# A change to a kernel

A Trainium2 kernel in raw Bass. Each change is traced through the code before it is run; then its result is given, and at the end why.

## The inputs

From the reference program:

~~~python
D_MODEL = 1024
BATCH = 1
SEQ = 256
DEPTH = 2
CHUNK = 64
N_META = 16
BLOCK = 128
N_MIXERS = 3
HEAD_DIM = 64
N_HEADS = D_MODEL // HEAD_DIM
N_KV_HEADS = 4
KV_GROUP = N_HEADS // N_KV_HEADS
KV_DIM = N_KV_HEADS * HEAD_DIM
WINDOW = 128
WINDOW_CHUNKS = WINDOW // CHUNK
ROPE_THETA = 10000.0
D_LRU = D_MODEL
LRU_BLOCK = 256
N_LRU_BLOCKS = D_LRU // LRU_BLOCK
CONV_WIDTH = 4
LRU_C = 8.0
D_FF = 2816
RMS_EPS = 1e-6
N_SB = len(range(0, DEPTH, N_MIXERS))
N_SWA = len(range(1, DEPTH, N_MIXERS))
N_LRU = len(range(2, DEPTH, N_MIXERS))
kernel_name = "hybrid_chunk_causal_sb_swa_rglru_macaron"
_drawn_inputs = setup_inputs
def setup_inputs(seed: int = 0) -> dict:
    key = jax.random.key(seed)
    ks = jax.random.split(key, 20)
    def nrm(k, shape, fan_in):
        return jax.random.normal(k, shape, jnp.float32) * fan_in ** -0.5
    u = jax.random.uniform(ks[18], (N_LRU, D_LRU), jnp.float32, minval=0.9, maxval=0.999)
    a_base = u ** (1.0 / LRU_C)
    lru_lambda = jnp.log(a_base) - jnp.log1p(-a_base)
    return {
        "x": jax.random.normal(ks[0], (BATCH, SEQ, D_MODEL), jnp.float32),
        "meta_tokens": jax.random.normal(ks[1], (N_META, D_MODEL), jnp.float32),
        "norm_g": 1.0 + 0.05 * jax.random.normal(ks[2], (DEPTH, 6, D_MODEL), jnp.float32),
        "ffn_w_gate": nrm(ks[3], (DEPTH, 2, D_MODEL, D_FF), D_MODEL),
        "ffn_w_up": nrm(ks[4], (DEPTH, 2, D_MODEL, D_FF), D_MODEL),
        "ffn_w_down": nrm(ks[5], (DEPTH, 2, D_FF, D_MODEL), D_FF),
        "sb_w_in": nrm(ks[6], (N_SB, D_MODEL, 3 * D_MODEL), D_MODEL),
        "sb_w_out": nrm(ks[7], (N_SB, D_MODEL, D_MODEL), D_MODEL),
        "swa_w_in": nrm(ks[8], (N_SWA, D_MODEL, D_MODEL + 2 * KV_DIM), D_MODEL),
        "swa_sinks": 0.5 * jax.random.normal(ks[9], (N_SWA, N_HEADS), jnp.float32),
        "swa_w_out": nrm(ks[10], (N_SWA, D_MODEL, D_MODEL), D_MODEL),
        "lru_w_in": nrm(ks[11], (N_LRU, D_MODEL, 2 * D_LRU), D_MODEL),
        "lru_conv_w": nrm(ks[12], (N_LRU, CONV_WIDTH, D_LRU), CONV_WIDTH),
        "lru_conv_b": 0.01 * jax.random.normal(ks[13], (N_LRU, D_LRU), jnp.float32),
        "lru_w_a": nrm(ks[14], (N_LRU, N_LRU_BLOCKS, LRU_BLOCK, LRU_BLOCK), LRU_BLOCK),
        "lru_b_a": 0.01 * jax.random.normal(ks[15], (N_LRU, D_LRU), jnp.float32),
        "lru_w_x": nrm(ks[16], (N_LRU, N_LRU_BLOCKS, LRU_BLOCK, LRU_BLOCK), LRU_BLOCK),
        "lru_b_x": 0.01 * jax.random.normal(ks[17], (N_LRU, D_LRU), jnp.float32),
        "lru_lambda": lru_lambda,
        "lru_w_out": nrm(ks[19], (N_LRU, D_LRU, D_MODEL), D_LRU),
    }
def setup_inputs(seed=0):
    import zlib
    import numpy as np
    out = dict(_drawn_inputs(seed))
    spreads = {}
    factors = {'swa_sinks': 8.0}
    for name, (base, spread) in spreads.items():
        noise = np.random.default_rng([zlib.crc32(name.encode()), seed]).standard_normal(out[name].shape)
        drawn = base * np.exp(spread * noise) if base else spread * noise
        out[name] = __import__('jax').numpy.asarray(drawn.astype(out[name].dtype))
    for name, factor in factors.items():
        out[name] = (out[name] * factor).astype(out[name].dtype)
    return out
~~~

## The kernel

This version passes the check below. Parts that the changes do not touch are left out, as marked.

~~~python
from contextlib import ExitStack
import numpy as np
import concourse.bass as bass
from concourse import mybir
P = 128
D = 1024
KT = D // P
SEQ = 256
META = 16
L = META + SEQ
DEPTH = 2
FF = 2816
HD = 64
NH = D // HD
NKV = 4
GROUP = NH // NKV
CHUNK = 64
THETA = 10000.0
EPS = 1e-6
SCALE = HD ** -0.5
HIDDEN = -1e30
PW = 2048
RAW_SLOTS = 2
SLOTS = 4
HALF = PW // 2
SB_KEY = [0, 128, L - P]
SB_Q0 = [0, 128, 256]
SB_COL = [16, 288, 0]
SB_W = 432
SB_PAD = P - 16
SW_TOKENS = [list(range(144)), list(range(META)) + list(range(80, L))]
SW_RUNS = [(0, 0, 144), (144, 0, META), (160, 80, 192)]
SW_KEYS = [len(t) for t in SW_TOKENS]
SW_COL = [0, 144]
SW_W = 352
SW_WIN = [(0, 0, 0), (0, 16, 112), (1, 0, 0), (1, 80, 48)]
SWA_PANELS = [4, 0, 1, 2, 3, 5]
SW_EXP, SW_LAG = 5, 8
CONST = {}
# ... lines 40 to 44 left out
CONST_W = _at
FEW = 2 * P
F32 = mybir.dt.float32
F32R = mybir.dt.float32r
ALU = mybir.AluOpType
ACT = mybir.ActivationFunctionType
AX = mybir.AxisListType
class Sub:
    def __init__(self, u, kind, g0, n_in, n_out, t_in, t_out):
        self.u, self.kind, self.g0, self.n_in, self.n_out = u, kind, g0, n_in, n_out
        self.layer, self.part = u // 3, u % 3
        self.pre = (self.layer * 6 + 2 * self.part) * KT
        self.post = self.pre + KT
        self.t_in, self.t_out = t_in, t_out
        self.factor = 1.0 if self.part == 1 else 0.5
        self.g_out = g0 + n_in
        self.end = g0 + n_in + n_out
def plan():
    subs, g = [], 0
    for u, (kind, n_in, n_out) in enumerate([("ffn", 22, 11), ("sb", 12, 4), ("ffn", 22, 11),
                                             ("ffn", 22, 11), ("swa", 6, 4), ("ffn", 22, 11)]):
        subs.append(Sub(u, kind, g, n_in, n_out, META if u == 5 else 0, META if u >= 4 else 0))
        g += n_in + n_out
    return subs, g
SUBS, PANELS = plan()
BANK_IN = [(0, 1), (2, 3), (4, 5), (6, 7)]
BANK_OUT = [4, 5, 6, 7, 0, 1, 2, 3]
BANK_POST, BANK_PRE = 6, 7
ROT_BANK = [4, 6, 4, 6, 4]
ROPE_AT = {0: 2, 3: 3, 6: 4}
HEAD = 3
def build(nc, x_in, meta_in, norm_g, w_gate, w_up, w_down, sb_w_in, sb_w_out,
          swa_w_in, swa_sinks, swa_w_out, const_in, out):
    ctx = ExitStack()
    with ctx:
        def sb(name, shape, dt=F32):
            return ctx.enter_context(nc.sbuf_tensor(name, shape, dt))
        def sem(name):
            return ctx.enter_context(nc.semaphore(name))
        ps = ctx.enter_context(nc.psum_tensor("ps", [P, 8, 512], F32))
# ... lines 85 to 91 left out
        fT = sb("fT", [P, KT, L])
        sq = sb("sq", [P, KT, L])
        gains = sb("gains", [P, DEPTH * 6 * KT])
        sinks = sb("sinks", [P, NH])
# ... lines 96 to 105 left out
        with ExitStack() as over:
            def ffn_sb(name, shape, dt=F32):
                return over.enter_context(nc.sbuf_tensor(name, shape, dt))
# ... lines 109 to 112 left out
        with ExitStack() as over:
            def mix_sb(name, shape, dt=F32):
                return over.enter_context(nc.sbuf_tensor(name, shape, dt))
# ... lines 116 to 119 left out
            sp = mix_sb("sp", [P, 2, SB_PAD + SB_W])
            w = mix_sb("w", [P, 3, SB_PAD + SB_W])
        with ExitStack() as over:
            def swa_sb(name, shape, dt=F32):
                return over.enter_context(nc.sbuf_tensor(name, shape, dt))
# ... lines 125 to 137 left out
            inv = swa_sb("inv", [P, 2, 2, GROUP])
        def cst(name, rows=P, a=0, b=None):
            lo, hi = CONST[name]
            return const[0:rows, lo + a:(hi if b is None else lo + b)]
        def spread(ap, n, t0):
            return ap[:, t0:L].unsqueeze(1).broadcast_to([P, n, L - t0])
        def x_rows(t):
            return t[:].rearrange("p a b -> p (a b)")[:, 0:2 * D].rearrange("p (a n) -> p a n", a=2)
        def meta_rows(t):
            return t[0:META].rearrange("p a b -> p (a b)")[:, 0:D]
# ... lines 148 to 157 left out
        x_turned = sem("x_turned")
# ... lines 159 to 164 left out
        f_sq = sem("f_sq")
        f_saved = sem("f_saved")
        f_saved2 = sem("f_saved2")
        f_acc = sem("f_acc")
        post_sum = sem("post_sum")
# ... lines 170 to 174 left out
        x_ready = sem("x_ready")
# ... lines 176 to 226 left out
        def steps(eng, n, body):
            if n >= 8:
                with eng.Fori(0, n // 4) as it:
                    for i in range(4):
                        body(i, it)
                rest = range(n // 4 * 4, n)
            else:
                rest = range(n)
            for i in rest:
                body(i, 0)
        def n_split(t):
            return min(t.n_out - 1, PANELS - t.g_out - SLOTS)
        block = ctx.enter_context(nc.Block())
        @block.sync
        def _(sp_eng):
            sp_eng.dma_start(x_rows(sq), x_in.rearrange("(a p) d -> p a d", p=P)).then_inc(x_landed, 16)
            def load(g, more, src):
                if g >= RAW_SLOTS:
                    sp_eng.wait_ge(lo_ready, 2 * (g - RAW_SLOTS + 1) + 2 * more)
                sp_eng.dma_start(raw[:, g % RAW_SLOTS, :].rearrange("p (k n) -> p k n", n=src.shape[-1]), src)\
                      .then_inc(raw_landed[g % RAW_SLOTS], 16)
            def columns(wt, i):
                return wt.rearrange("(k p) n -> p k n", p=P)[:, :, bass.ds(256 * i, 256)]
            def rows(wt, i):
                return wt.rearrange("(r c p) n -> p r c n", c=2, p=P)[:, bass.ds(i, 1)].rearrange(
                    "p r c n -> p (r c) n")
            def pairs(lo, n, body):
                with sp_eng.Fori(0, n // 2) as it:
                    for c in range(2):
                        body(lo + c, 2 * it, 2 * it + c)
                if n % 2:
                    body(lo + n - 1, 0, n - 1)
# ... lines 259 to 282 left out
            for n in range(4):
# ... lines 284 to 288 left out
                sp_eng.dma_start(out_v[a, :, 512 * half:512 * half + 512],
                                 x_rows(sq)[:, a, 512 * half:512 * half + 512]).then_inc(out_stored, 16)
            sp_eng.wait_ge(out_stored, 64)
        @block.gpsimd
        def _(pool):
            pool.wait_ge(proj_drained, 1)
            nc.gpsimd.memset(sp[:, :, 0:SB_PAD], 0.0).then_inc(pad_zero, 1)
            nc.gpsimd.memset(w[:, :, 0:SB_PAD], 0.0).then_inc(pad_zero, 1)
            pool.wait_ge(const_in_sem, 16)
            for b in range(5):
# ... lines 299 to 303 left out
                nc.gpsimd.tensor_tensor(rot_c[:], qkv[:, 2 * b:2 * b + 2, :],
                                        spread(cst("cos"), 2, 0), ALU.mult).then_inc(rc_ready, 1)
                if b == 2:
                    pool.wait_ge(proj_drained, drained_before[4] + 6)
# ... lines 308 to 316 left out
        def _(a):
            def conv_hi(g, it=0):
                if g >= PANELS:
                    return
                a.wait_ge(raw_landed[g % RAW_SLOTS], 16 * (g // RAW_SLOTS + 1) + 32 * it)
                if g >= SLOTS:
                    a.wait_ge(panel_done, g - SLOTS + 1 + 4 * it)
                for c in range(2):
                    part = slice(c * HALF, (c + 1) * HALF)
                    nc.scalar.copy(w_hi[:, g % SLOTS, part], raw[:, g % RAW_SLOTS, part]).then_inc(hi_ready, 1)
            def split_y(b):
                t0 = SUBS[b].t_in
                for d in range(KT):
                    a.wait_ge(x_ready, KT * b + d + 1)
                    nc.scalar.activation(y_hi[:, d, t0:L], xT[:, d, t0:L], ACT.Copy,
                                         scale=gains[:, SUBS[b].pre + d:SUBS[b].pre + d + 1]).then_inc(yh_ready, 1)
                    if b == 0 and d == 3:
                        conv_hi(0)
                if b == 0:
                    a.dma_start(const[:, FEW:CONST_W], const_in[:, FEW:CONST_W]).then_inc(const_in_sem, 16)
                    conv_hi(1)
                    conv_hi(2)
                for c in range(2):
                    nc.scalar.activation(fT[:, 4 * c:4 * c + 4, t0:L], xT[:, 4 * c:4 * c + 4, t0:L],
                                         ACT.Square).then_inc(x_sq, 1)
                conv_hi(SUBS[b].g0 + 3)
                a.wait_ge(pre_var, b + 1)
                nc.scalar.activation(pre_ln[:, t0:L], pre_ms[:, t0:L], ACT.Ln).then_inc(pre_log, 1)
                a.wait_ge(pre_log, b + 1)
                nc.scalar.activation(rms_inv[:, t0:L], pre_ln[:, t0:L], ACT.Exp, scale=-0.5).then_inc(rms_ready, 1)
                if SUBS[b].kind == "ffn":
                    nc.scalar.preload_act_table_set("silu_and_others")
            a.dma_start(const[:, 0:FEW], const_in[:, 0:FEW]).then_inc(few_landed, 16)
            a.dma_start(meta_rows(fT), meta_in).then_inc(x_landed, 16)
            a.dma_start(g_rows[:], norm_g.rearrange("l n (k p) -> (l n k) p", p=P)).then_inc(small_landed, 16)
            a.dma_start(s_row[:], swa_sinks).then_inc(small_landed, 16)
            nc.scalar.preload_act_table_set("natural_log_exp_and_others")
            a.wait_ge(small_T, 1)
            nc.scalar.copy(gains[:], ps[:, 7, 288:288 + 96]).then_inc(small_ready, 1)
            nc.scalar.copy(sinks[:], ps[:, 7, 384:384 + NH]).then_inc(small_ready, 1)
            a.wait_ge(small_ready, 2)
            split_y(0)
            for t in SUBS:
                if t.kind == "ffn":
                    base = pairs_before[t.u]
                    def in_step(i, it):
                        conv_hi(t.g0 + i + 4, it)
                        j = i // 2
                        if i % 2 == 0:
                            a.wait_ge(gate_ready, base + j + 1 + 2 * it)
                            nc.scalar.activation(act[:, j % 2, :, t.t_in:L], act[:, j % 2, :, t.t_in:L],
                                                 ACT.Silu).then_inc(silu_ready, 1)
                        else:
                            a.wait_ge(h_ready, base + j + 1 + 2 * it)
                            nc.scalar.copy(h_hi[:, bass.ds(2 * j + 4 * it, 2), t.t_in:L],
                                           hid[:, j % 2, :, t.t_in:L]).then_inc(hh_ready, 1)
                    steps(a, 22, in_step)
                elif t.kind == "sb":
                    steps(a, t.n_in, lambda i, it: conv_hi(t.g0 + i + 4, it))
                    for n in range(0, 6, 2):
                        a.wait_ge(v_turned, n + 1)
                        nc.scalar.copy(v_tok[:, n // 2, 0:512], ps[:, 2 + n, :]).then_inc(v_saved_a, 1)
                    for st in range(NH + 5):
# ... lines 380 to 382 left out
                        if 3 <= st < NH + 3:
                            h = st - 3
                            a.wait_ge(d_ready, h + 1)
                            nc.scalar.activation(w[:, h % 3, SB_PAD:], w[:, h % 3, SB_PAD:], ACT.Exp).then_inc(w_ready, 1)
                        if st < NH:
                            a.wait_ge(e_exp, st + 1)
# ... lines 389 to 405 left out
                    def exps(h):
                        gq, q = h // GROUP, h // GROUP % 2
                        if h % GROUP == 0:
                            a.wait_ge(snk_sum, gq + 1)
                            nc.scalar.activation(snk[:, q], snk[:, q], ACT.Exp).then_inc(snk_exp, 1)
                        for c in range(2):
                            k0, k1 = SW_COL[c], SW_COL[c] + SW_KEYS[c]
                            nc.scalar.activation(s[:, gq % 3, h % GROUP, k0:k1], s[:, gq % 3, h % GROUP, k0:k1],
                                                 ACT.Exp, bias=neg[:, q, c, h % GROUP:h % GROUP + 1],
                                                 accum_out=tot[:, q, c, h % GROUP:h % GROUP + 1]).then_inc(p_exp, 1)
                    def save_o(q):
                        a.wait_ge(o_done, NH + 2 * q + 2)
                        nc.scalar.copy(y_hi[:, q, META:L], ps[:, 6 + q % 2, 0:256]).then_inc(oh_ready, 1)
# ... lines 419 to 441 left out
                for n in range(3):
                    a.wait_ge(f_done, KT * k + 2 * n + 2)
                    b0 = BANK_OUT[2 * n]
                    nc.scalar.activation(sq[:, 2 * n:2 * n + 2, t0:L], ps[:, b0:b0 + 2, t0:L], ACT.Square)\
                        .then_inc(f_sq, 1)
                    nc.scalar.copy(fT[:, 2 * n:2 * n + 2, t0:L], ps[:, b0:b0 + 2, t0:L]).then_inc(f_saved, 1)
                for d in range(6, 8):
                    a.wait_ge(f_done, KT * k + d + 1)
                    nc.scalar.activation(sq[:, d, t0:L], ps[:, BANK_OUT[d], t0:L], ACT.Square).then_inc(f_sq, 1)
                a.wait_ge(post_var, k + 1)
                nc.scalar.activation(post_ln[:, t0:L], post_ms[:, t0:L], ACT.Ln,
# ... lines 453 to 457 left out
                else:
                    for n in range(0, 4, 2):
                        a.wait_ge(out_turned, n + 1)
                        nc.scalar.copy(x_rows(sq)[:, n // 2, 0:512], ps[:, n, :]).then_inc(out_a, 1)
        @block.vector
        def _(v):
            def conv_lo(g, it=0):
                if g >= PANELS:
                    return
                for c in range(2):
                    part = slice(c * HALF, (c + 1) * HALF)
                    v.wait_ge(hi_ready, 2 * g + c + 1 + 8 * it)
                    nc.vector.tensor_tensor(w_lo[:, g % SLOTS, part], raw[:, g % RAW_SLOTS, part],
                                            w_hi[:, g % SLOTS, part].bitcast(F32), ALU.subtract).then_inc(lo_ready, 1)
            def y_low(b, d):
                t0 = SUBS[b].t_in
                v.wait_ge(yh_ready, KT * b + d + 1)
                nc.vector.scalar_tensor_tensor(
                    out=y_lo[:, d, t0:L], in0=xT[:, d, t0:L],
                    scalar=gains[:, SUBS[b].pre + d:SUBS[b].pre + d + 1],
                    in1=y_hi[:, d, t0:L].bitcast(F32), op0=ALU.mult, op1=ALU.subtract).then_inc(yl_ready, 1)
            def pre_norm(b):
# ... lines 480 to 482 left out
                for n, m in enumerate((4, 2, 1)):
                    nc.vector.tensor_tensor(fT[:, 0:m, t0:L], fT[:, 0:m, t0:L], fT[:, m:2 * m, t0:L],
                                            ALU.add).then_inc(x_acc, 1)
                    v.wait_ge(x_acc, 3 * b + n + 1)
                conv_lo(t.g0 + 3)
                v.wait_ge(pre_sum, b + 1)
                nc.vector.tensor_scalar(pre_ms[:, t0:L], ps[:, BANK_PRE, t0:L], 1.0 / D, EPS,
                                        ALU.mult, ALU.add).then_inc(pre_var, 1)
                v.wait_ge(pre_var, b + 1)
                nc.vector.tensor_scalar(eps_ms[:, t0:L], pre_ms[:, t0:L], EPS, None, ALU.mult).then_inc(eps_ready, 1)
                v.wait_ge(eps_ready, b + 1)
                v.wait_ge(rms_ready, b + 1)
            for d in range(KT):
                v.wait_ge(x_turned, d + 1)
                nc.vector.tensor_copy(xT[:, d, :], ps[:, d, 0:L]).then_inc(x_ready, 1)
                if d == 0:
                    v.wait_ge(small_ready, 2)
                else:
                    y_low(0, d - 1)
                if d == 4:
                    conv_lo(0)
            y_low(0, KT - 1)
            conv_lo(1)
            conv_lo(2)
            pre_norm(0)
            for t in SUBS:
                if t.kind == "ffn":
                    base = pairs_before[t.u]
                    t0 = t.t_in
                    def in_step(i, it):
# ... lines 513 to 515 left out
                        if i % 2 == 0:
                            nc.vector.tensor_tensor(act[:, j % 2, :, t0:L], ps[:, b0:b0 + 2, t0:L],
                                                    spread(rms_inv, 2, t0), ALU.mult).then_inc(gate_ready, 1)
                            conv_lo(t.g0 + i + 4, it)
                        else:
                            v.wait_ge(silu_ready, base + j + 1 + 2 * it)
# ... lines 522 to 531 left out
                else:
                    def rope(b):
                        b0 = ROT_BANK[b]
                        v.wait_ge(rot_done, b + 1)
                        nc.vector.tensor_tensor(rot_s[:], ps[:, b0:b0 + 2, 0:L], spread(cst("sin"), 2, 0),
                                                ALU.mult).then_inc(rs_ready, 1)
                        v.wait_ge(rs_ready, b + 1)
                        v.wait_ge(rc_ready, b + 1)
                        nc.vector.tensor_tensor(qkv[:, 2 * b:2 * b + 2, :], rot_s[:], rot_c[:],
                                                ALU.add).then_inc(roped, 1)
                        v.wait_ge(roped, b + 1)
                    def drain(i, it):
                        b0 = BANK_IN[i % 4][0]
                        v.wait_ge(panel_done, t.g0 + i + 1 + 4 * it)
                        nc.vector.tensor_tensor(qkv[:, bass.ds(2 * i + 8 * it, 2), :], ps[:, b0:b0 + 2, 0:L],
                                                spread(rms_inv, 2, 0), ALU.mult).then_inc(proj_drained, 1)
                        if t.kind == "swa" and i == 3:
                            v.wait_ge(const_in_sem, 16)
                            rope(0)
                        if t.kind == "swa" and i == 4:
                            rope(1)
                        if t.kind == "sb" or i < 2:
                            conv_lo(t.g0 + i + 4, it)
                        elif i == 3:
                            conv_lo(t.g0 + 6)
                            conv_lo(t.g0 + 7)
                    steps(v, t.n_in, drain)
                if t.kind == "sb":
                    v.wait_ge(const_in_sem, 16)
                    for st in range(NH + 6):
                        if st == 2:
# ... lines 563 to 566 left out
                        if st < NH:
# ... lines 568 to 570 left out
                            nc.vector.scalar_tensor_tensor(out=z[:, st % 4], in0=ps[:, st % 2, 0:SB_W],
                                                           scalar=SCALE, in1=cst("mask_sb"), op0=ALU.mult,
                                                           op1=ALU.add).then_inc(z_ready, 1)
                            v.wait_ge(z_ready, st + 1)
                            if st >= 2:
# ... lines 576 to 579 left out
                        if 1 <= st < NH + 1:
# ... lines 581 to 584 left out
                            nc.vector.scalar_tensor_tensor(out=sp[:, h % 2, SB_PAD:], in0=z[:, h % 4], scalar=0.0,
                                                           in1=e[:, h % 2], op0=ALU.max,
                                                           op1=ALU.add).then_inc(sp_ready, 1)
                        if 3 <= st < NH + 3:
                            h = st - 3
# ... lines 590 to 599 left out
                elif t.kind == "swa":
                    v.wait_ge(const_in_sem, 16)
                    def mask_scores(h):
                        gq = h // GROUP
                        v.wait_ge(s_done, h + 1)
                        if gq >= 3:
                            v.wait_ge(pt_done, GROUP * (gq - 2))
                        nc.vector.scalar_tensor_tensor(out=s[:, gq % 3, h % GROUP], in0=ps[:, h % 4, 0:SW_W],
                                                       scalar=SCALE, in1=cst("mask_sw"), op0=ALU.mult,
                                                       op1=ALU.add).then_inc(s_ready, 1)
                    def maxima(gq, half):
                        q, hs = gq % 2, slice(2 * half, 2 * half + 2)
                        v.wait_ge(s_ready, GROUP * gq + 2 * half + 2)
                        for c in range(2):
                            nc.vector.tensor_reduce(top[:, q, c, hs],
                                                    s[:, gq % 3, hs, SW_COL[c]:SW_COL[c] + SW_KEYS[c]],
                                                    AX.X, ALU.max).then_inc(stat, 1)
                    def sink_maxima(gq):
                        q = gq % 2
                        v.wait_ge(stat, 5 * gq + 4)
                        sk = sinks[:, GROUP * gq:GROUP * gq + GROUP].unsqueeze(1).broadcast_to([P, 2, GROUP])
                        nc.vector.tensor_tensor(top[:, q], top[:, q], sk, ALU.max).then_inc(stat, 1)
                        v.wait_ge(stat, 5 * gq + 5)
                        nc.vector.tensor_scalar(neg[:, q], top[:, q], -1.0, None, ALU.mult).then_inc(top_ready, 1)
                        v.wait_ge(top_ready, gq + 1)
                        nc.vector.tensor_tensor(snk[:, q], neg[:, q], sk, ALU.add).then_inc(snk_sum, 1)
                    def normalise(gq, half):
                        q, hs = gq % 2, slice(2 * half, 2 * half + 2)
# ... lines 628 to 639 left out
                    def save_o(q):
                        v.wait_ge(oh_ready, 8 + q + 1)
                        nc.vector.tensor_tensor(y_lo[:, q, META:L], ps[:, 6 + q % 2, 0:256],
                                                y_hi[:, q, META:L].bitcast(F32), ALU.subtract).then_inc(ol_ready, 1)
                    for st in range(NH + SW_LAG + 3):
                        if st in ROPE_AT:
                            rope(ROPE_AT[st])
                        if st < NH:
                            mask_scores(st)
                        if st % GROUP == 2 and st < NH:
                            maxima(st // GROUP, 0)
                        if st % GROUP == 0 and 1 <= st // GROUP <= NKV:
                            maxima(st // GROUP - 1, 1)
                            sink_maxima(st // GROUP - 1)
                        if st % GROUP == 3 and 1 <= st // GROUP <= NKV:
                            normalise(st // GROUP - 1, 0)
                        if st % GROUP == 1 and 2 <= st // GROUP <= NKV + 1:
                            normalise(st // GROUP - 2, 1)
                        h = st - SW_LAG
                        if h >= 3 and (h - 3) % 2 == 0 and (h - 3) // 2 < NH // 2:
                            save_o((h - 3) // 2)
                    conv_lo(t.g_out + 2)
                    conv_lo(t.g_out + 3)
                steps(v, n_split(t), lambda i, it: conv_lo(t.g_out + i + 4, it))
                k, t0 = t.u, t.t_out
                v.wait_ge(f_sq, 5 * k + 2)
                nc.vector.tensor_tensor(sq[:, 0:2, t0:L], sq[:, 0:2, t0:L], sq[:, 2:4, t0:L],
                                        ALU.add).then_inc(f_acc, 1)
                v.wait_ge(f_acc, 2 * k + 1)
                nc.vector.tensor_tensor(sq[:, 0, t0:L], sq[:, 0, t0:L], sq[:, 1, t0:L], ALU.add).then_inc(f_acc, 1)
                for d in range(6, 8):
                    v.wait_ge(f_sq, 5 * k + d - 2)
                    nc.vector.tensor_copy(fT[:, d, t0:L], ps[:, BANK_OUT[d], t0:L]).then_inc(f_saved2, 1)
                v.wait_ge(post_sum, k + 1)
                if t.kind == "ffn":
                    nc.vector.scalar_tensor_tensor(out=post_ms[:, t0:L], in0=ps[:, BANK_POST, t0:L],
                                                   scalar=1.0 / D, in1=eps_ms[:, t0:L], op0=ALU.mult,
                                                   op1=ALU.add).then_inc(post_var, 1)
                else:
                    nc.vector.tensor_scalar(post_ms[:, t0:L], ps[:, BANK_POST, t0:L], 1.0 / D, EPS,
                                            ALU.mult, ALU.add).then_inc(post_var, 1)
                v.wait_ge(post_ready, k + 1)
                v.wait_ge(f_saved, 3 * k + 3)
                v.wait_ge(f_saved2, 2 * k + 2)
                def u_of(d):
                    if d < KT:
                        if d >= 2:
                            v.wait_ge(x_ready, KT * (k + 1) + d - 1)
                        nc.vector.tensor_tensor(scaled[:, d % 2, t0:L], fT[:, d, t0:L], post_f[:, t0:L],
                                                ALU.mult).then_inc(u_ready, 1)
                u_of(0)
                for d in range(KT):
                    u_of(d + 1)
                    v.wait_ge(u_ready, KT * k + d + 1)
                    nc.vector.scalar_tensor_tensor(out=xT[:, d, t0:L], in0=scaled[:, d % 2, t0:L],
                                                   scalar=gains[:, t.post + d:t.post + d + 1],
                                                   in1=xT[:, d, t0:L], op0=ALU.mult,
                                                   op1=ALU.add).then_inc(x_ready, 1)
                    if t.u < 5 and d >= 1:
                        y_low(t.u + 1, d - 1)
                if t.u < 5:
                    y_low(t.u + 1, KT - 1)
                    pre_norm(t.u + 1)
                else:
                    for n in range(1, 4, 2):
                        v.wait_ge(out_turned, n + 1)
                        nc.vector.tensor_copy(x_rows(sq)[:, n // 2, 512:1024], ps[:, n, :]).then_inc(out_d, 1)
        @block.tensor
        def _(pe):
            def three(dst, slot, col, yh, yl, first, last):
                pc = slice(col, col + P)
                nc.tensor.matmul(dst, w_lo[:, slot, pc], yh, start=first, stop=False)
                nc.tensor.matmul(dst, w_hi[:, slot, pc], yh, start=False, stop=False)
                return nc.tensor.matmul(dst, w_hi[:, slot, pc], yl, start=False, stop=last)
            pe.wait_ge(few_landed, 16)
            pe.wait_ge(x_landed, 32)
            for d in range(KT):
                if d == 2:
                    pe.wait_ge(small_landed, 32)
                    nc.tensor.transpose(ps[:, 7, 288:288 + 96], g_rows[:], cst("ident", 96, 0, 96))
                    nc.tensor.matmul(ps[:, 7, 384:384 + NH], cst("ones", 1), s_row[:], start=True, stop=True)\
                        .then_inc(small_T, 1)
                if d == 7:
                    pe.wait_ge(small_ready, 2)
                nc.tensor.transpose(ps[:, d, 0:META], meta_rows(fT)[:, P * d:P * d + P], cst("ident", META, 0, META))
                for c in range(2):
                    mm = nc.tensor.transpose(ps[:, d, META + P * c:META + P * c + P],
                                             x_rows(sq)[:, c, P * d:P * d + P], cst("ident"))
                mm.then_inc(x_turned, 1)
            for t in SUBS:
                t0 = t.t_in
                head = HEAD if t.u else 1
                for k in range(KT):
                    if k == KT - 1 and t.u:
                        pe.wait_ge(x_acc, 3 * t.u + 3)
                        nc.tensor.matmul(ps[:, BANK_PRE, t0:L], cst("ones"), fT[:, 0, t0:L],
                                         start=True, stop=True).then_inc(pre_sum, 1)
                    pe.wait_ge(yh_ready, KT * t.u + k + 1)
                    if k < KT - 1:
                        for i in range(head):
                            g = t.g0 + i
                            if k in (0, 4):
                                pe.wait_ge(lo_ready, 2 * g + 1 + k // 4)
                            for c in range(2):
                                dst = ps[:, BANK_IN[i][c], t0:L]
                                pc = slice(256 * k + P * c, 256 * k + P * c + P)
                                nc.tensor.matmul(dst, w_lo[:, g % SLOTS, pc], y_hi[:, k, t0:L],
                                                 start=(k == 0), stop=False)
                                nc.tensor.matmul(dst, w_hi[:, g % SLOTS, pc], y_hi[:, k, t0:L],
                                                 start=False, stop=False)
                        pe.wait_ge(yl_ready, KT * t.u + k + 1)
                        for i in range(head):
                            g = t.g0 + i
                            for c in range(2):
                                pc = slice(256 * k + P * c, 256 * k + P * c + P)
                                nc.tensor.matmul(ps[:, BANK_IN[i][c], t0:L], w_hi[:, g % SLOTS, pc],
                                                 y_lo[:, k, t0:L], start=False, stop=False)
                    else:
                        pe.wait_ge(yl_ready, KT * t.u + k + 1)
# ... lines 759 to 764 left out
                def in_panel(i, it):
                    g = t.g0 + i
                    pe.wait_ge(lo_ready, 2 * g + 2 + 8 * it)
                    if i < 3:
                        pass
                    elif i == 3:
                        pe.wait_ge(pre_var, t.u + 1)
                    elif t.kind == "ffn":
                        done, n = (gate_ready, h_ready)[i % 2], pairs_before[t.u] + (i - 4) // 2 + 1
                        pe.wait_ge(done, n + 2 * it)
                    else:
                        pe.wait_ge(proj_drained, drained_before[t.u] + i - 3 + 4 * it)
                    for c in range(2):
                        for k in range(KT):
                            mm = three(ps[:, BANK_IN[i % 4][c], t0:L], g % SLOTS, 256 * k + P * c,
                                       y_hi[:, k, t0:L], y_lo[:, k, t0:L], k == 0, k == KT - 1)
                    mm.then_inc(panel_done, 1)
                def rotate(b):
                    if b == 0:
                        pe.wait_ge(const_in_sem, 16)
                    pe.wait_ge(proj_drained, drained_before[4] + (3, 4, 4, 4, 5)[b])
                    if b >= 2:
                        pe.wait_ge(rs_ready, b - 1)
                    for c in range(2):
                        mm = nc.tensor.matmul(ps[:, ROT_BANK[b] + c, 0:L], cst("rot"), qkv[:, 2 * b + c, :],
                                              start=True, stop=True)
                    mm.then_inc(rot_done, 1)
                for i in range(head, 3):
                    in_panel(i, 0)
                if t.u == 0:
                    pe.wait_ge(x_acc, 3)
                    nc.tensor.matmul(ps[:, BANK_PRE, t0:L], cst("ones"), fT[:, 0, t0:L],
                                     start=True, stop=True).then_inc(pre_sum, 1)
                in_panel(3, 0)
                if t.kind == "swa":
                    rotate(0)
                    in_panel(4, 0)
                    rotate(1)
                    in_panel(5, 0)
                else:
                    steps(pe, t.n_in - 4, lambda i, it: in_panel(i + 4, it))
                if t.kind == "sb":
                    qd = drained_before[t.u]
                    def scores(h):
                        r = slice(HD * (h % 2), HD * (h % 2) + HD)
                        if h >= 2:
                            pe.wait_ge(z_ready, h - 1)
                        for n in (2, 0, 1):
                            k0, width = SB_KEY[n], max(L - SB_Q0[n], P)
                            queries = qkv[r, h // 2:h // 2 + 2, :].rearrange("p a t -> p (a t)")
                            mm = nc.tensor.matmul(ps[:, h % 2, SB_COL[n]:SB_COL[n] + width],
                                                  qkv[r, KT + h // 2, k0:k0 + P],
                                                  queries[:, SB_Q0[n]:SB_Q0[n] + width], start=True, stop=True)
                        mm.then_inc(z_done, 1)
                    def running_sums(h):
                        pe.wait_ge(sp_ready, h + 1)
                        if h >= 2:
                            pe.wait_ge(d_ready, h - 1)
                        else:
                            pe.wait_ge(v_saved_a, 1)
                            pe.wait_ge(v_saved_d, 1)
                        for n, m in ((2, 2), (0, 0), (0, 1), (0, 2), (1, 1), (1, 2)):
                            at, src = SB_COL[n] + SB_Q0[m] - SB_Q0[n], SB_PAD + SB_COL[m]
                            back = SB_PAD if m == 2 and n < 2 else 0
                            width = max(L - SB_Q0[m], P) - back
                            mm = nc.tensor.matmul(ps[:, 2 + h % 2, at - back:at + width],
                                                  cst("tri" if m == n else "ones"),
                                                  sp[:, h % 2, src - back:src + width],
                                                  start=(m == n), stop=(m == 2), skip_group_check=True)
                        mm.then_inc(c_done, 1)
                    def values(h):
                        pe.wait_ge(w_ready, h + 1)
                        q = h // 2
                        if h == 0:
                            pe.wait_ge(v_saved_a, 3)
                            pe.wait_ge(v_saved_d, 3)
                        if q >= 2:
                            pe.wait_ge(ol_ready, q - 1)
                        r = slice(HD * (h % 2), HD * (h % 2) + HD)
                        for n in range(3):
                            back = SB_PAD if n == 2 else 0
                            src = SB_PAD + SB_COL[n]
                            mm = nc.tensor.matmul(ps[r, 4 + q % 2, SB_Q0[n] - back:L],
                                                  v_tok[:, n, HD * h:HD * h + HD],
                                                  w[:, h % 3, src - back:src + L - SB_Q0[n]],
                                                  start=(n == 0), stop=(n == 2), skip_group_check=True)
                        mm.then_inc(o_done, 1)
                    pe.wait_ge(const_in_sem, 16)
# ... lines 853 to 869 left out
                elif t.kind == "swa":
                    def scores(h):
                        r = slice(HD * (h % 2), HD * (h % 2) + HD)
                        kv = h // GROUP
                        if h % 4 == 0:
                            pe.wait_ge(roped, 2 + h // 4)
                            pe.wait_ge(kd_ready, 12)
                        if h >= 4:
                            pe.wait_ge(s_ready, h - 3)
                        for c in range(2):
                            mm = nc.tensor.matmul(ps[:, h % 4, SW_COL[c]:SW_COL[c] + SW_KEYS[c]],
                                                  qkv[r, 2 + h // 2, META + P * c:META + P * c + P],
                                                  kd[r, kv, SW_COL[c]:SW_COL[c] + SW_KEYS[c]], start=True, stop=True)
                        mm.then_inc(s_done, 1)
                    def turn(h):
                        pr = s[:, h // GROUP % 3, h % GROUP]
                        pe.wait_ge(p_ready, 2 * h + 2)
                        if h >= 2:
                            pe.wait_ge(pt_saved, h - 1)
                        elif h == 0:
                            pe.wait_ge(rs_ready, 5)
                        for n, (c, k0, _) in enumerate(SW_WIN):
                            mm = nc.tensor.transpose(ps[:, 4 + h % 2, P * n:P * n + P],
                                                     pr[:, SW_COL[c] + k0:SW_COL[c] + k0 + P], cst("ident"))
                        mm.then_inc(pt_done, 1)
                    def values(h):
                        q = h // 2
                        r = slice(HD * (h % 2), HD * (h % 2) + HD)
                        vc = slice(HD * (h // GROUP), HD * (h // GROUP) + HD)
                        pe.wait_ge(pt_saved, h + 1)
                        if h == 0:
                            pe.wait_ge(v_saved_a, 5)
                        if q >= 2:
                            pe.wait_ge(ol_ready, 8 + q - 1)
                        for n, (c, _, zero) in enumerate(SW_WIN):
                            mm = nc.tensor.matmul(ps[r, 6 + q % 2, P * c:P * c + P], vt[:, n, vc],
                                                  p_t[:, h % 2, P * n:P * n + P], start=(zero == 0),
                                                  stop=(zero > 0))
                        mm.then_inc(o_done, 1)
                    def turn_v():
                        pe.wait_ge(win_ready, 4)
                        pe.wait_ge(rs_ready, 4)
                        for n in range(4):
                            for c in range(2):
                                at = 256 * (n % 2) + P * c
                                mm = nc.tensor.transpose(ps[:, 6 + n // 2, at:at + P], v_win[:, c, n, :], cst("ident"))
                            if n % 2:
                                mm.then_inc(v_turned, 1)
                    rotate(2)
                    rotate(3)
                    pe.wait_ge(proj_drained, drained_before[4] + 6)
                    for st in range(NH + SW_LAG + 1):
                        if st < NH:
                            scores(st)
                        if st == 2:
                            rotate(4)
                        if st == 4:
                            turn_v()
                        if 0 <= st - SW_LAG < NH:
                            turn(st - SW_LAG)
                        if st - SW_LAG >= 1:
                            values(st - SW_LAG - 1)
                t0 = t.t_out
                src_hi, src_lo = (h_hi, h_lo) if t.kind == "ffn" else (y_hi, y_lo)
                def out_panel(i, it, first=False, last=False):
                    g = t.g_out + i
                    pe.wait_ge(lo_ready, 2 * g + 2 + 8 * it)
                    if t.kind == "ffn":
                        pe.wait_ge(hl_ready, pairs_before[t.u] + i + 1 + 4 * it)
                    elif first:
                        pe.wait_ge(ol_ready, 8 if t.kind == "sb" else 16)
                    for d in range(KT):
                        if first and t.kind == "ffn" and d % 2 == 0:
                            pe.wait_ge((gate_ready, h_ready)[d // 2 % 2], pairs_before[t.u] + 10 + d // 4)
                        for c in range(2):
                            mm = three(ps[:, BANK_OUT[d], t0:L], g % SLOTS, D * c + P * d,
                                       src_hi[:, 2 * i + c + 8 * it, t0:L], src_lo[:, 2 * i + c + 8 * it, t0:L],
                                       first and c == 0, last and c == 1)
                        if last:
                            mm.then_inc(f_done, 1)
                            if d == 6:
                                post_sums(0, 4)
                    if last:
                        post_sums(5, 6, 7)
                    else:
                        mm.then_inc(panel_done, 1)
                def post_sums(*tiles):
                    for d in tiles:
                        if d == 0:
                            pe.wait_ge(f_acc, 2 * t.u + 2)
                            pe.wait_ge(f_saved, 3 * t.u + 2)
                        else:
                            pe.wait_ge(f_sq, 5 * t.u + (3 if d < 6 else d - 2))
                        mm = nc.tensor.matmul(ps[:, BANK_POST, t0:L], cst("ones"), sq[:, d, t0:L],
                                              start=(d == 0), stop=(d == 7))
                        if d == 5:
                            mm.then_inc(panel_done, 1)
                    if d == 7:
                        mm.then_inc(post_sum, 1)
                out_panel(0, 0, first=True)
                steps(pe, t.n_out - 2, lambda i, it: out_panel(i + 1, it))
                out_panel(t.n_out - 1, 0, last=True)
            for n in range(4):
                for c in range(4):
                    d = 4 * (n % 2) + c
                    pe.wait_ge(x_ready, KT * 6 + d + 1)
                    mm = nc.tensor.transpose(ps[:, n, P * c:P * c + P],
                                             xT[:, d, META + P * (n // 2):META + P * (n // 2) + P], cst("ident"))
                mm.then_inc(out_turned, 1)
_INS = ["x", "meta_tokens", "norm_g", "ffn_w_gate", "ffn_w_up", "ffn_w_down", "sb_w_in", "sb_w_out",
# ... lines 980 to 982 left out
    def part(name):
        lo, hi = CONST[name]
        return c[:, lo:hi]
# ... lines 986 to 1007 left out
def kernel(**inputs):
# ... lines 1009 to 1014 left out
    for name in _INS:
        a = _np.ascontiguousarray(inputs[name])
        arrays[f"in_{name}_dram"] = a
        args.append(nc.dram_tensor(f"in_{name}_dram", a.shape, _mybir.dt.from_np(a.dtype), kind="ExternalInput").ap())
    c = constants()
    arrays["const_dram"] = c
    args.append(nc.dram_tensor("const_dram", c.shape, F32, kind="ExternalInput").ap())
    args.append(nc.dram_tensor("out_0_dram", (1, SEQ, D), F32, kind="ExternalOutput").ap())
# ... lines 1023 to 1027 left out
~~~

## The check

Each version is built for the chip and then run in the instruction-level simulator with its race detector on. The run must end, and the outputs must be finite and agree with the reference within bounds. A version can fail by a data race, a semaphore race, a deadlock, NaN or inf, wrong values, a read of memory that it has not written, or a refusal by the build. The simulator fills memory that was never written with NaN and refuses most reads of bytes that still belong to an earlier tile.

## Change 1, to the kernel above

~~~diff
--- before.py
+++ after.py
@@ -71,7 +71,7 @@
 BANK_OUT = [4, 5, 6, 7, 0, 1, 2, 3]
 BANK_POST, BANK_PRE = 6, 7
 ROT_BANK = [4, 6, 4, 6, 4]
-ROPE_AT = {0: 2, 3: 3, 6: 4}
+ROPE_AT = {2: 3, 5: 4}
 HEAD = 3
 def build(nc, x_in, meta_in, norm_g, w_gate, w_up, w_down, sb_w_in, sb_w_out,
           swa_w_in, swa_sinks, swa_w_out, const_in, out):
@@ -330,8 +330,6 @@
                     a.wait_ge(x_ready, KT * b + d + 1)
                     nc.scalar.activation(y_hi[:, d, t0:L], xT[:, d, t0:L], ACT.Copy,
                                          scale=gains[:, SUBS[b].pre + d:SUBS[b].pre + d + 1]).then_inc(yh_ready, 1)
-                    if b == 0 and d == 3:
-                        conv_hi(0)
                 if b == 0:
                     a.dma_start(const[:, FEW:CONST_W], const_in[:, FEW:CONST_W]).then_inc(const_in_sem, 16)
                     conv_hi(1)
@@ -351,6 +349,7 @@
             a.dma_start(g_rows[:], norm_g.rearrange("l n (k p) -> (l n k) p", p=P)).then_inc(small_landed, 16)
             a.dma_start(s_row[:], swa_sinks).then_inc(small_landed, 16)
             nc.scalar.preload_act_table_set("natural_log_exp_and_others")
+            conv_hi(0)
             a.wait_ge(small_T, 1)
             nc.scalar.copy(gains[:], ps[:, 7, 288:288 + 96]).then_inc(small_ready, 1)
             nc.scalar.copy(sinks[:], ps[:, 7, 384:384 + NH]).then_inc(small_ready, 1)
@@ -492,6 +491,7 @@
                 nc.vector.tensor_scalar(eps_ms[:, t0:L], pre_ms[:, t0:L], EPS, None, ALU.mult).then_inc(eps_ready, 1)
                 v.wait_ge(eps_ready, b + 1)
                 v.wait_ge(rms_ready, b + 1)
+            conv_lo(0)
             for d in range(KT):
                 v.wait_ge(x_turned, d + 1)
                 nc.vector.tensor_copy(xT[:, d, :], ps[:, d, 0:L]).then_inc(x_ready, 1)
@@ -499,8 +499,6 @@
                     v.wait_ge(small_ready, 2)
                 else:
                     y_low(0, d - 1)
-                if d == 4:
-                    conv_lo(0)
             y_low(0, KT - 1)
             conv_lo(1)
             conv_lo(2)
@@ -550,6 +548,7 @@
                             rope(0)
                         if t.kind == "swa" and i == 4:
                             rope(1)
+                            rope(2)
                         if t.kind == "sb" or i < 2:
                             conv_lo(t.g0 + i + 4, it)
                         elif i == 3:
@@ -665,7 +664,11 @@
                 v.wait_ge(f_sq, 5 * k + 2)
                 nc.vector.tensor_tensor(sq[:, 0:2, t0:L], sq[:, 0:2, t0:L], sq[:, 2:4, t0:L],
                                         ALU.add).then_inc(f_acc, 1)
-                v.wait_ge(f_acc, 2 * k + 1)
+                v.wait_ge(f_acc, 3 * k + 1)
+                v.wait_ge(f_sq, 5 * k + 3)
+                nc.vector.tensor_tensor(sq[:, 0:2, t0:L], sq[:, 0:2, t0:L], sq[:, 4:6, t0:L],
+                                        ALU.add).then_inc(f_acc, 1)
+                v.wait_ge(f_acc, 3 * k + 2)
                 nc.vector.tensor_tensor(sq[:, 0, t0:L], sq[:, 0, t0:L], sq[:, 1, t0:L], ALU.add).then_inc(f_acc, 1)
                 for d in range(6, 8):
                     v.wait_ge(f_sq, 5 * k + d - 2)
@@ -689,13 +692,16 @@
                                                 ALU.mult).then_inc(u_ready, 1)
                 u_of(0)
                 for d in range(KT):
-                    u_of(d + 1)
+                    if d > 0:
+                        u_of(d + 1)
                     v.wait_ge(u_ready, KT * k + d + 1)
                     nc.vector.scalar_tensor_tensor(out=xT[:, d, t0:L], in0=scaled[:, d % 2, t0:L],
                                                    scalar=gains[:, t.post + d:t.post + d + 1],
                                                    in1=xT[:, d, t0:L], op0=ALU.mult,
                                                    op1=ALU.add).then_inc(x_ready, 1)
-                    if t.u < 5 and d >= 1:
+                    if d == 0:
+                        u_of(1)
+                    elif t.u < 5:
                         y_low(t.u + 1, d - 1)
                 if t.u < 5:
                     y_low(t.u + 1, KT - 1)
@@ -800,6 +806,7 @@
                     rotate(0)
                     in_panel(4, 0)
                     rotate(1)
+                    rotate(2)
                     in_panel(5, 0)
                 else:
                     steps(pe, t.n_in - 4, lambda i, it: in_panel(i + 4, it))
@@ -823,14 +830,17 @@
                         else:
                             pe.wait_ge(v_saved_a, 1)
                             pe.wait_ge(v_saved_d, 1)
-                        for n, m in ((2, 2), (0, 0), (0, 1), (0, 2), (1, 1), (1, 2)):
-                            at, src = SB_COL[n] + SB_Q0[m] - SB_Q0[n], SB_PAD + SB_COL[m]
-                            back = SB_PAD if m == 2 and n < 2 else 0
-                            width = max(L - SB_Q0[m], P) - back
-                            mm = nc.tensor.matmul(ps[:, 2 + h % 2, at - back:at + width],
-                                                  cst("tri" if m == n else "ones"),
-                                                  sp[:, h % 2, src - back:src + width],
-                                                  start=(m == n), stop=(m == 2), skip_group_check=True)
+                        c, keys = ps[:, 2 + h % 2, :], sp[:, h % 2, SB_PAD:]
+                        for n, m in ((2, 2), (0, 0), (0, 1), (1, 1)):
+                            at, width = SB_COL[n] + SB_Q0[m] - SB_Q0[n], max(L - SB_Q0[m], P)
+                            nc.tensor.matmul(c[:, at:at + width], cst("tri" if m == n else "ones"),
+                                             keys[:, SB_COL[m]:SB_COL[m] + width],
+                                             start=(m == n), stop=(n == m == 2), skip_group_check=True)
+                        at = SB_COL[0] + 208
+                        dst = c[:, at:at + 2 * (L - P)].rearrange("p (a b) -> p a b", a=2)[:, :, 0:64]
+                        last = sp[:, h % 2, SB_PAD - 48:SB_PAD + 16].unsqueeze(1).broadcast_to([P, 2, 64])
+                        mm = nc.tensor.matmul(dst, cst("ones"), last, start=False, stop=True,
+                                              skip_group_check=True)
                         mm.then_inc(c_done, 1)
                     def values(h):
                         pe.wait_ge(w_ready, h + 1)
@@ -915,14 +925,12 @@
                                 mm = nc.tensor.transpose(ps[:, 6 + n // 2, at:at + P], v_win[:, c, n, :], cst("ident"))
                             if n % 2:
                                 mm.then_inc(v_turned, 1)
-                    rotate(2)
                     rotate(3)
+                    rotate(4)
                     pe.wait_ge(proj_drained, drained_before[4] + 6)
                     for st in range(NH + SW_LAG + 1):
                         if st < NH:
                             scores(st)
-                        if st == 2:
-                            rotate(4)
                         if st == 4:
                             turn_v()
                         if 0 <= st - SW_LAG < NH:
@@ -947,25 +955,22 @@
                                        first and c == 0, last and c == 1)
                         if last:
                             mm.then_inc(f_done, 1)
-                            if d == 6:
-                                post_sums(0, 4)
                     if last:
-                        post_sums(5, 6, 7)
+                        post_sums()
                     else:
                         mm.then_inc(panel_done, 1)
-                def post_sums(*tiles):
-                    for d in tiles:
+                def post_sums():
+                    for d in (0, 6, 7):
                         if d == 0:
-                            pe.wait_ge(f_acc, 2 * t.u + 2)
+                            pe.wait_ge(f_acc, 3 * t.u + 3)
                             pe.wait_ge(f_saved, 3 * t.u + 2)
                         else:
-                            pe.wait_ge(f_sq, 5 * t.u + (3 if d < 6 else d - 2))
+                            pe.wait_ge(f_sq, 5 * t.u + d - 2)
                         mm = nc.tensor.matmul(ps[:, BANK_POST, t0:L], cst("ones"), sq[:, d, t0:L],
                                               start=(d == 0), stop=(d == 7))
-                        if d == 5:
+                        if d == 0:
                             mm.then_inc(panel_done, 1)
-                    if d == 7:
-                        mm.then_inc(post_sum, 1)
+                    mm.then_inc(post_sum, 1)
                 out_panel(0, 0, first=True)
                 steps(pe, t.n_out - 2, lambda i, it: out_panel(i + 1, it))
                 out_panel(t.n_out - 1, 0, last=True)
~~~

### Trace

1. Hunks in order.
- `ROPE_AT` becomes `{2: 3, 5: 4}`.
- Scalar `conv_hi(0)` moves ahead of the `small_T` wait (raw slot 0, `w_hi` slot 0, `hi_ready`).
- Vector `conv_lo(0)` moves ahead of the `xT` copies (`lo_ready`).
- `rope(2)` moves into `drain` at i = 4 (`rot_s`, banks 4 and 5, `roped`).
- The post-norm squares gain a third vector add of `sq[4:6]`, so `f_acc` counts 3 per sub-layer.
- `u_of(1)` goes after the first `xT` update (`scaled`, `u_ready`, `x_ready`).
- PE `rotate(2)` goes before `in_panel(5)`.
- `running_sums` turns six matmuls into five in bank 2 + h % 2 (`c_done`).
- `rotate(3)` and `rotate(4)` both precede the SWA score loop.
- `post_sums` handles tiles 0, 6, 7 after d = 7 (bank 6, `panel_done`, `post_sum`).

2. Early conversion. `conv_hi(0)` waits only for `raw_landed[0]` at 16, and `load` has no wait for g < 2. Panel 0 is still the first pair of `hi_ready` increments. Vector then waits for 1 and 2 and raises `lo_ready` to 2. PE needs neither to raise `small_T`, so no ring forms. The new scalar copy precedes the `gains` copy but touches only `raw` and `w_hi`. This place closes.

3. Rotation banks. Panel 2 used banks 4 and 5, `in_panel(3)` 6 and 7, `in_panel(4)` 0 and 1, `in_panel(5)` 2 and 3. `rotate(2)` writes banks 4 and 5 after `rs_ready` reaches 1, meaning `rope(0)` has read them. It reads `qkv[4:6]`, written by drain 2, and waits for 4 drains. `rotate(3)` waits for `rs_ready` 2 on banks 6 and 7. `rotate(4)` waits for `rs_ready` 3 and 5 drains, and reads `qkv[8:10]` from drain 4. No overwrite is left open.

4. Can `rope(2)` in drain 4 block the drain that PE needs? It needs `rot_done` 3; PE gives this before `in_panel(5)`, from 4 drains and `rs_ready` 1, both already present. It needs `rc_ready` 3, which the pool raises before its wait for 6 drains. Constants lines 299 to 303 are left out, so a further pool wait there is not judged. `in_panel(5)` itself asks for 2 drains. Scores at h = 4, 8, 12 need `roped` 3, 4, 5: 3 is reached in drain 4, 4 at vector step 2, 5 at vector step 5. `turn_v` at PE step 4 needs `rs_ready` 4, and vector step 2 supplies that after scores 0 and 1. `turn(0)` at step 8 needs `rs_ready` 5 before bank 4 is reused. The order is live.

5. Squares. For k = 0, `f_sq` reaches 2 (tiles 0 to 3), then 3 (tiles 4 and 5). The adds raise `f_acc` to 1, 2, 3, with waits at 1 and 2 between them; PE waits for 3. For k = 5 the values are 16, 17, 18, and PE waits for 18. Tile 0 then carries tiles 0 to 5, and PE adds 6 and 7 after `f_sq` 5u + 4 and 5u + 5. The total is complete.

6. Bank 6 and `panel_done`. Bank 6 held output tile 2; `f_saved` at 3u + 2 follows the scalar copy of banks 6 and 7, so the overwrite is ordered. One `panel_done` increment remains, on the d = 0 matmul, which follows every weight read; matmuls complete in program order. The scalar pieces needed for it depend on `f_done`, all raised earlier. No cycle.

7. `u_of`. At d = 0 the order is `u_of(0)`, update 0, `u_of(1)`. At d = 1, `u_of(2)` waits for `x_ready` 8(k+1) + 1, which is update 0, before rewriting `scaled[0]`; `u_ready` 8k + 2 was raised by `u_of(1)`. At d = 7, `u_of(8)` does nothing. For the last sub-layer `y_low` is skipped by `elif t.u < 5`. Each of the eight tiles is still made once.

8. `running_sums`, columns. With L = 272:
- (2,2) writes 0 to 127, start True.
- (0,0) writes 16 to 287, start True.
- (0,1) writes 144 to 287, start False.
- (1,1) writes 288 to 431, start True.
- The last matmul: `at` = 16 + 208 = 224, range 224 to 511, viewed as two rows of 144, first 64 of each, hence columns 224 to 287 and 368 to 431.
The source `sp` columns 64 to 127 are 48 pad zeros and the 16 columns of key tile 2, read twice by broadcast. They line up with 272 to 287 and 416 to 431, which are queries 256 to 271 of tiles 0 and 1. Both access patterns stay inside one bank and its 512 columns. Geometry is right.

9. `running_sums`, written bits. Does the last matmul, `start=False`, add in both blocks? The Trainium skill's PSUM page states that a starting matmul clears the bits of the whole 2 KiB bank on the quadrants it writes, not only its own columns, and that a later matmul without it overwrites where the bit is clear. All five matmuls share bank 2 + h % 2 and all 128 partitions. After (0,0) and (0,1) the bits of 16 to 287 are set. Then (1,1), with `start=(m == n)` True, clears them and sets only 288 to 431. The last matmul finds 368 to 431 set and adds there; it finds 224 to 287 clear and overwrites. In the former order (0,2) ran before (1,1), so tile 0 was finished before the clearing, and (1,2) touched only 304 to 431.

10. Effect, for every head. Columns 224 to 271 (queries 208 to 255 against keys 0 to 127) become zero, a product with pad zeros. Columns 272 to 287 keep only the key-tile-2 sum, losing tiles 0 and 1. Those sums are the accumulated softplus of later keys which suppress distant keys. With about zero in their place, the exponentiated weights of up to 128 far keys are of order exp(z) rather than strongly suppressed. Values remain finite, since z is moderate and hidden entries start at -1e30. The lines between `c_done` and `d_ready` are left out, but `w` is made by `ACT.Exp` from a result that needs these sums. `skip_group_check=True` removes the group check, and no wait can restore the bits.

11. Weighing. Semaphore counts, rotation banks and the new square tree hold on the printed lines. The bit loss in step 9 is fixed by PE program order and occurs on every schedule, for queries 208 to 271 of all 16 heads in layer 0. The run should end normally with finite outputs that differ from the reference well beyond rounding.

Verdict before the run: it gives wrong values (chance of passing: 6 in 100).

### Result

The version failed with a data race.

~~~text
PsumBankConflict: PSUM bank conflict (core 0): PE WRITE(ps) and the earlier DVE READ(ps) both use PSUM bank 1, partitions 0-31, and nothing orders them: the earlier instruction is DVE instruction #4 and engine PE is only synchronized with DVE instructions through #3.
Prior Instruction I-1547 : DVE TensorCopy wait:S[x_turned]>=2 out=[dt.float32@xT_set+272:[[2176, 128], [1, 272]]] in=[dt.float32@ps_set+512:[[4096, 128], [1, 272]]]  update:S[x_ready]++1
Current Instruction I-3252 :  PE Matmult out=[dt.float32@ps_set+512:[[4096, 128], [1, 272]]] in=[dt.float32r@y_hi_set:[[2176, 128], [1, 272]], dt.float32r@w_lo_set+128:[[8192, 128], [1, 128]]] start_tensor_calc=True stop_tensor_calc=False tile_size=(128, 128) tile_position=(0, 0) 
~~~

## Trying a fix

PE and DVE both use PSUM bank 1. The PE matmul with `w_lo_set+128` is the k = 0, c = 1 product of panel 0. The DVE reader is the `xT` copy of d = 1, signalling `x_ready` 2. DVE order is two subtractions of `conv_lo(0)`, copy 0 (#3), copy 1 (#4). PE waits for `yh_ready` 1, which rests on `x_ready` 1, and `lo_ready` 1. Formerly `conv_lo(0)` followed copy 4, so `lo_ready` 1 covered copy 1; moving it ahead of the loop removed that cover. PE must wait for `x_ready` 2 before bank 1 is restarted, which keeps the early conversion. Banks 2 and up are first used after `yl_ready` 8, behind all copies. Step 9 holds too: `start` on (1,1) clears tile 0's bits. Only (2,2) and (0,0) should start; (1,1) then finds clear bits and overwrites.

~~~diff
--- before.py
+++ after.py
@@ -745,4 +745,6 @@
                         for i in range(head):
                             g = t.g0 + i
+                            if t.u == 0 and k == 0:
+                                pe.wait_ge(x_ready, 2)
                             if k in (0, 4):
                                 pe.wait_ge(lo_ready, 2 * g + 1 + k // 4)
@@ -836,5 +838,5 @@
                             nc.tensor.matmul(c[:, at:at + width], cst("tri" if m == n else "ones"),
                                              keys[:, SB_COL[m]:SB_COL[m] + width],
-                                             start=(m == n), stop=(n == m == 2), skip_group_check=True)
+                                             start=(m == n != 1), stop=(n == m == 2), skip_group_check=True)
                         at = SB_COL[0] + 208
                         dst = c[:, at:at + 2 * (L - P)].rearrange("p (a b) -> p a b", a=2)[:, :, 0:64]
~~~

Copy 1 needs only `x_turned` 2, raised before PE reaches the new wait, so it adds no ring. In `running_sums`, (0,0) clears the bank; (1,1) overwrites columns 288 to 431, and the last matmul adds in both blocks. No count changes. The remaining risk is an unprinted wait, chiefly the pool's before `rc_ready` 3 now that `rope(2)` is early, or an unprinted user of `f_acc`. The printed orders all close, so passing is likelier than not. Chance of passing: 83 in 100.

The patched version passed the check.

The run confirms that the two hunks together pass; the patched version was not run on a chip. The wait on `x_ready` 2 cures the race and keeps the early `conv_lo(0)`; PE's first head products can no longer precede copy 1. The `start` hunk was not tested alone. "Copy 1 needs only `x_turned` 2" is false: its queue first passes `hi_ready` 1 and 2 and `small_ready` 2, all reachable. The pool wait before `rc_ready` 3 was a guess at left-out lines.

## Why change 1 failed

The deciding rule is that TensorE and VectorE must be kept apart on each PSUM bank and quadrant; it is in the message, and the Trainium skill's PSUM page agrees. Before the change the place of `conv_lo(0)` in the vector queue gave that order. `yl_ready` 1 would give it too, but that wait stands after these matmuls.

The second hunk rests on the same page: a starting matmul clears the written bits of its whole bank, and a later one without `start` overwrites where they are clear. No run showed this fault by itself.

A chip can be harmed by the race too, by a collision error, wrong reads or overwritten x; how often is not run.

The trace in hindsight. Step 2 went wrong. It ends "This place closes" after testing only for a ring and for "touches only `raw` and `w_hi`". It assumed that raising `lo_ready` earlier cost nothing, and did not ask what PE's wait on it had also guaranteed. Listing the vector instructions before the new increment, against the banks of the first head matmuls, shows copy 1 uncovered. The trace did not visit PE's head loop.

Steps 8 and 9 hold in their numbers. That makes wrong values likely as a second fault, though no run reached it in the failing version. The patched version keeps the five matmuls and takes `start` from (1,1), so the bits that (0,0) and (0,1) set survive until the last matmul. Step 10's claim that "z is moderate" was not shown. Step 11's "The run should end normally" fell with step 2, since the conflict comes at the first head panel, before layer 0's attention.

To carry over. When an instruction that raises a semaphore is moved ahead of others on its queue, list every wait on that semaphore and check which accesses passed over by the move it used to cover, PSUM banks included.
